# A change to a kernel

A Trainium2 kernel in raw Bass. Each change is traced through the code before it is run; then its result is given, and at the end why.

## The inputs

From the reference program:

~~~python
D_MODEL = 1024
BATCH = 1
SEQ = 256
DEPTH = 2
N_MIXERS = 4
ROPE_THETA = 500000.0
NORM_EPS = 1e-6
QBLK = 128
NEG_INF = -1e30
POS_BIG = 1e30
D_FF = ((-(-8 * D_MODEL // 3) + 255) // 256) * 256
NSA_HEAD_DIM = 64
NSA_HEADS = D_MODEL // NSA_HEAD_DIM
NSA_KV_HEADS = 4
CMP_LEN = 32
CMP_STRIDE = 16
CMP_HIDDEN = 4 * NSA_HEAD_DIM
SEL_LEN = 64
SEL_TOP = 16
NSA_WIN = 512
MLA_HEADS = 16
MLA_NOPE = 64
MLA_ROPE = 32
MLA_V = 64
MLA_Q_LORA = 768
MLA_KV_LORA = 256
SWA_HEADS = 16
SWA_KV_HEADS = 2
SWA_HEAD_DIM = 64
SWA_WIN = 128
DIFF_HEAD_DIM = 64
DIFF_HEADS = D_MODEL // (2 * DIFF_HEAD_DIM)
kernel_name = "hybrid_nsa_mla_swa_diff_interleaved"
~~~

The reference program's inputs, by name, type and shape:

~~~text
x: float32 [1, 256, 1024]
positions: int32 [1, 256]
ln_mix_pre: float32 [2, 1024]
ln_mix_post: float32 [2, 1024]
ln_ffn_pre: float32 [2, 1024]
ln_ffn_post: float32 [2, 1024]
ffn_w_gate: float32 [2, 1024, 2816]
ffn_w_up: float32 [2, 1024, 2816]
ffn_w_down: float32 [2, 2816, 1024]
nsa_w_in: float32 [1, 1024, 2608]
nsa_cmp_pe_k: float32 [1, 32, 64]
nsa_cmp_w1_k: float32 [1, 2048, 256]
nsa_cmp_w2_k: float32 [1, 256, 64]
nsa_cmp_pe_v: float32 [1, 32, 64]
nsa_cmp_w1_v: float32 [1, 2048, 256]
nsa_cmp_w2_v: float32 [1, 256, 64]
nsa_w_out: float32 [1, 1024, 1024]
mla_w_in: float32 [1, 1024, 1056]
mla_q_norm: float32 [1, 768]
mla_kv_norm: float32 [1, 256]
mla_w_q_up: float32 [1, 768, 1536]
mla_w_kv_up: float32 [1, 256, 2048]
mla_w_out: float32 [1, 1024, 1024]
swa_w_in: float32 [0, 1024, 1280]
swa_sinks: float32 [0, 16]
swa_w_out: float32 [0, 1024, 1024]
diff_w_in: float32 [0, 1024, 3072]
diff_lam_q1: float32 [0, 64]
diff_lam_k1: float32 [0, 64]
diff_lam_q2: float32 [0, 64]
diff_lam_k2: float32 [0, 64]
diff_subln: float32 [0, 128]
diff_w_out: float32 [0, 1024, 1024]
~~~

## The kernel

This version passes the check below. Parts that the changes do not touch are left out, as marked.

~~~python
import math
from contextlib import ExitStack
import concourse.bass as bass
from concourse import mybir
from concourse.alu_op_type import AluOpType as ALU
F32 = mybir.dt.float32
F32R = mybir.dt.float32r
I32 = mybir.dt.int32
ACT = mybir.ActivationFunctionType
AX = mybir.AxisListType
P = 128
SEQ, D, F = 256, 1024, 2816
T = SEQ // P
# ... lines 14 to 16 left out
HD = 64
HEADS = 16
QUAD = 4
TURNS = HEADS // QUAD
UNITS = T * QUAD
KVW = 256
CMP_STRIDE, CMP_LEN = 16, 32
NCMP = SEQ // CMP_STRIDE - 1
CROWS = QUAD * NCMP
CK = CMP_LEN * HD // P
GATES = 3 * HEADS
NOPE, ROPE = 64, 32
# ... lines 29 to 33 left out
SLOT = 2048
# ... lines 35 to 38 left out
def two_pi_parts():
    parts, rest = [], TWO_PI
    for _ in range(3):
        unit = 2.0 ** (math.floor(math.log2(rest)) - 7)
        part = math.floor(rest / unit) * unit
# ... lines 44 to 52 left out
NSA_OUT = NSA_Q1 + 3 * (TURNS - 1)
# ... lines 54 to 60 left out
class Tally:
    def __init__(self, eng, sem):
        self.eng, self.sem, self.n = eng, sem, 0
    def link(self, ins):
        ins.then_inc(self.sem, 1)
        self.n += 1
        self.eng.wait_ge(self.sem, self.n)
def trunk(nc, x, positions, inv_freq, gains, lat_gain, nsa_w_in, pe_k, pe_v, w1_k, w1_v, w2_k, w2_v, nsa_w_out,
          mla_w_in, w_q_up, w_kv_up, mla_w_out, w_gate_up, w_down, out):
    with ExitStack() as ctx:
# ... lines 71 to 73 left out
        def sem(name):
            if name not in sems:
                sems[name] = ctx.enter_context(nc.semaphore(name))
            return sems[name]
# ... lines 78 to 120 left out
        blockmask = sb("blockmask", [P, QUAD])
# ... lines 122 to 142 left out
        w2 = w2_.rearrange("p (v c n) -> p v c n", v=2, c=2)
        vbd = vbd_.rearrange("p (g n) -> p g n", g=TURNS)
# ... lines 145 to 147 left out
        hidcT_rep = hidcT_[:, 2 * CROWS:].rearrange("p (c g i n) -> p c g i n", c=2, g=TURNS, i=QUAD)
# ... lines 149 to 165 left out
        bank = [ctx.enter_context(nc.psum_tensor(f"bank{i}", [P, 512], F32)) for i in range(8)]
        def rows(w, c0, n, cols):
            return w[c0 * P:(c0 + n) * P, cols].rearrange("(c p) n -> p c n", p=P)
# ... lines 169 to 172 left out
        def home(n):
            for first in (FFN0, MLA_IN, FFN1):
                if first <= n < first + 2:
                    return more_hi[n - first], more_lo[n - first]
            if n in (NSA_OUT, MLA_OUT + 3):
                return part_hi, part_lo
            s = (n - 1) % 3 if NSA_OUT < n < NSA_OUT + 4 else n % 3
            return w_hi[s], w_lo[s]
# ... lines 181 to 192 left out
        def split_hi(act, n, width, turn=None, part=None):
            s, (hi, _), cols = n % 3, home(n), piece(width, part)
            if part != 1:
                act.wait_ge(loaded[s], 16 * (n // 3 + 1) if turn is None else turn * 16 + 16 * (n // 3 + 1))
                if turn is not None:
                    act.wait_ge(weights_used, at(n, turn, -2))
                elif n in (FFN0, FFN0 + 1):
                    act.wait_ge(sem("nsa_out"), T * TURNS + 1)
                elif n in (FFN1, FFN1 + 1):
                    act.wait_ge(sem("mla_out"), T * TURNS + 1)
                elif n >= 3:
                    act.wait_ge(weights_used, used_before(n))
            ins = act.activation(hi[:, cols], raw[s][:, cols], ACT.Copy)
            if part != 0:
                ins.then_inc(hi_ready, 1)
        def split_lo(dve, n, width, turn=None, part=None):
            s, (hi, lo), cols = n % 3, home(n), piece(width, part)
            if part != 1:
                dve.wait_ge(hi_ready, at(n, turn, 1))
            ins = dve.tensor_tensor(lo[:, cols], raw[s][:, cols], hi[:, cols].bitcast(F32), ALU.subtract)
            if part != 0:
                ins.then_inc(lo_ready, 1)
        def take(pe, n, turn=None):
            pe.wait_ge(lo_ready, at(n, turn, 1))
# ... lines 217 to 220 left out
        def project(pe, n, dst, chunks, width, first=0, total=KC, base=0, ts=range(T), done=True):
            hi, lo = home(n)
            for c in range(chunks):
                for t in ts:
                    tok = slice(t * P, (t + 1) * P)
# ... lines 226 to 232 left out
        def project_down(pe, n, stat_hi, stat_lo, t, chunks=range(2), stop=False):
            hi, lo = home(n)
            for c in chunks:
                for half in range(2):
                    at_ = c * D + half * 512
# ... lines 238 to 241 left out
        def wait_used(eng, n, turn=None):
# ... lines 243 to 265 left out
        def post_root(tally, s, t, n):
# ... lines 267 to 271 left out
            for half in range(2):
# ... lines 273 to 277 left out
                ins = act.activation(squares, acc(s, t, half)[:], ACT.Square, accum_out=stat(s, t, 4 + half))
                if t == 0 and half == 0:
                    ins.then_inc(sem("half_squared"), 1)
# ... lines 281 to 289 left out
        def gained(dve, s, t, n):
# ... lines 291 to 296 left out
            for half in ((1, 0) if t == 0 else (0, 1)):
# ... lines 298 to 300 left out
                dve.tensor_tensor(u[:, t, cols], acc(s, t, half)[:], gain[:, g, cols],
                                  ALU.mult).then_inc(sem(f"gained{s}"), 1)
        inverted, inverses = [0], {}
        def invert(tally, root_, total, width, rest=EPS, done=None):
# ... lines 305 to 312 left out
            ins = dve.tensor_tensor(root_, root_, b, ALU.mult)
            if done is None:
                tally.link(ins)
            else:
                ins.then_inc(done, 1)
# ... lines 318 to 322 left out
        def post_norm(tally, s, t, go_on=True):
            dve = tally.eng
            dve.wait_ge(sem(f"gained{s}"), 2 * t + 2)
            for half in range(2):
                cols = slice(half * 512, (half + 1) * 512)
                dve.scalar_tensor_tensor(h[:, t, cols], u[:, t, cols], stat(s, t, 7), h[:, t, cols],
                                         ALU.mult, ALU.add).then_inc(sem(f"h_ready{s}"), 1)
# ... lines 330 to 332 left out
        def pre_norm(dve, s, t, half):
            wait_gain(dve, 2 * s)
            cols = slice(half * 512, (half + 1) * 512)
            dve.tensor_tensor(u[:, t, cols], h[:, t, cols], gain[:, 2 * s % 4, cols],
                              ALU.mult).then_inc(sem(f"u_ready{s}"), 1)
# ... lines 338 to 416 left out
        def piece_lo(dve, s, j):
            dst, src = piece_views(j, act_lo)
            hi, _ = piece_views(j, act_hi)
            dve.wait_ge(sem(f"o{s}_hi"), j + 1)
            dve.tensor_tensor(dst, src, hi.bitcast(F32), ALU.subtract).then_inc(sem(f"o{s}_lo"), 1)
# ... lines 422 to 425 left out
        def rope(tally, view, half, c, s, shape, last_sem=None):
# ... lines 427 to 439 left out
            tally.link(dve.tensor_tensor(tmp(0), x1, c, ALU.mult))
            tally.link(dve.tensor_tensor(tmp(1), x2, s, ALU.mult))
            tally.link(dve.tensor_tensor(tmp(2), x2, c, ALU.mult))
            tally.link(dve.tensor_tensor(tmp(3), x1, s, ALU.mult))
            tally.link(dve.tensor_tensor(x1, tmp(0), tmp(1), ALU.subtract))
            ins = dve.tensor_tensor(x2, tmp(2), tmp(3), ALU.add)
            if last_sem is None:
                tally.link(ins)
            else:
                ins.then_inc(last_sem, 1)
        def heads_table(tab, heads, step):
            a = tab[:, 0:T, 0:16:step]
            return a.unsqueeze(2).to_broadcast([P, T, heads, 16 // step])
        block = ctx.enter_context(nc.Block())
        @block.sync
        def _(sp):
            def load(n, src, turn=None):
                s = n % 3
                if n >= 3:
                    sp.wait_ge(lo_ready, at(n, turn, -2))
                chunks, width = src.shape[1], src.shape[2]
                dst = raw[s][:, 0:chunks * width].rearrange("p (c n) -> p c n", c=chunks)
                sp.dma_start(dst, src).then_inc(loaded[s], 16)
            def load_ffn(base, layer):
                def gate_up(n, j, half, turn=None):
                    load(n, rows(w_gate_up[layer], 4 * half, 4, bass.ds(j * 2 * FB, 2 * FB)), turn)
                def down(n, j, turn=None):
                    load(n, w_down[layer][bass.ds(j * FB, FB), :].rearrange("(c p) n -> p c n", p=P), turn)
# ... lines 468 to 474 left out
            def block_cols(lo, n):
                return slice(lo, lo + n)
            sp.dma_start(h[:, 0, :], x[0:P, :]).then_inc(sem("x_loaded0"), 16)
            sp.dma_start(gain[:, 0, :], gains[0:1, :].to_broadcast([P, D])).then_inc(sem("first_gain_loaded"), 16)
            for b in range(3):
                for half in range(2):
                    load(NSA_KV + 2 * b + half, rows(nsa_w_in, 4 * half, 4, block_cols(D + 512 * b, 512)))
                    if b == 0 and half == 0:
                        sp.dma_start(h[:, 1, :], x[P:2 * P, :]).then_inc(sem("x_loaded1"), 16)
            load(NSA_GATES, rows(nsa_w_in, 0, KC, block_cols(D + 6 * KVW, GATES)))
            for first, w in ((NSA_W1K, w1_k), (NSA_W1V, w1_v)):
                for half in range(2):
                    load(first + half, rows(w, 8 * half, 8, block_cols(0, 256)))
            def load_q(n, cols, turn=None):
                for k in range(3):
                    load(n + k, rows(nsa_w_in, 3 * k, (3, 3, 2)[k], cols), turn)
            load_q(NSA_Q0, block_cols(0, KVW))
# ... lines 492 to 498 stand in the diff
                    load(MLA_IN + 2 * b + half, rows(mla_w_in, 4 * half, 4, block_cols(512 * b, 512)))
            load(MLA_IN + 4, rows(mla_w_in, 0, KC, block_cols(D, ROPE)))
            def load_up(n, q_cols, kv_cols, turn=None):
                for k in range(2):
                    load(n + k, rows(w_q_up, 3 * k, 3, q_cols), turn)
                load(n + 2, rows(w_kv_up, 0, KVC, kv_cols), turn)
            load_up(MLA_UP0, block_cols(0, QUAD * DK), block_cols(0, QUAD * 2 * HD))
            with sp.Fori(0, TURNS - 1) as turn:
                load_up(MLA_UP1, bass.ds((turn + 1) * (QUAD * DK), QUAD * DK),
                        bass.ds((turn + 1) * (QUAD * 2 * HD), QUAD * 2 * HD), turn)
            for m in range(4):
                load(MLA_OUT + m, rows(mla_w_out, 4 * (m // 2), 4, block_cols(512 * (m % 2), 512)))
            load_ffn(FFN1, 1)
            for t in range(T):
                for half in range(2):
                    sp.wait_ge(sem("h_ready3"), 2 * t + half + 1)
                    cols = slice(half * 512, (half + 1) * 512)
# ... lines 516 to 518 left out
        def _(pool):
            pool.memset(eps[:], EPS).then_inc(sem("eps"), 1)
            pool.dma_start(pos_i[:], positions).then_inc(sem("pos_loaded"), 16)
            pool.dma_start(invf[:], inv_freq.to_broadcast([P, 16])).then_inc(sem("pos_loaded"), 16)
# ... lines 523 to 526 left out
            def load_gain(i, layer):
                pool.dma_start(gain[:, i, :], gains[4 * layer + i:4 * layer + i + 1, :].to_broadcast([P, D])) \
# ... lines 529 to 531 left out
            for v, w in enumerate((w2_k, w2_v)):
                pool.dma_start(w2[:, v, :, :], w.rearrange("(c p) n -> p c n", p=P)).then_inc(sem("w2_loaded"), 16)
# ... lines 534 to 536 left out
            pool.memset(blockmask[:], 1.0).then_inc(sem("masks0"), 1)
            pool.wait_ge(sem("masks0"), 4)
            pool.affine_select(out=mask[:, P:SEQ], in_=mask[:, P:SEQ], compare_op=ALU.is_ge, fill=NEG, base=0,
                               pattern=[[-1, P]], channel_multiplier=1).then_inc(sem("masks"), 1)
            for t in range(T):
                base = t * P - (CMP_LEN - 1)
                pool.affine_select(out=cmask[:, t, :], in_=cmask[:, t, :], compare_op=ALU.is_ge, fill=NEG, base=base,
                                   pattern=[[-CMP_STRIDE, NCMP]], channel_multiplier=1).then_inc(sem("masks"), 1)
                pool.affine_select(out=anyvalid[:, t:t + 1], in_=anyvalid[:, t:t + 1], compare_op=ALU.is_ge,
                                   fill=0.0, base=base, pattern=[[0, 1]],
                                   channel_multiplier=1).then_inc(sem("masks"), 1)
            pool.affine_select(out=blockmask[:], in_=blockmask[:], compare_op=ALU.is_ge, fill=0.0, base=0,
                               pattern=[[-NCMP, QUAD]], channel_multiplier=1).then_inc(sem("blockmask0"), 1)
            pool.wait_ge(sem("blockmask0"), 1)
            pool.affine_select(out=blockmask[:], in_=blockmask[:], compare_op=ALU.is_ge, fill=0.0, base=NCMP - 1,
                               pattern=[[NCMP, QUAD]], channel_multiplier=-1).then_inc(sem("masks"), 1)
            for a in (qT[:], kT, kcT, cT, vbd):
                pool.memset(a, 0.0).then_inc(sem("padded"), 1)
            pool.wait_ge(sem("padded"), 5)
            pool.memset(c2T[0][HD:P, :, SEQ - 1:SEQ], 0.0).then_inc(sem("padded"), 1)
            pool.wait_ge(sem("padded"), 6)
# ... lines 558 to 560 left out
            for i, used in enumerate(("u_ready0", "h_ready0", "u_ready1", "h_ready1")):
                pool.wait_ge(sem(used), 2 * T)
                load_gain(i, 1)
                if i == 1:
                    pool.dma_start(lat_g[:], lat_gain.to_broadcast([P, D])).then_inc(sem("lat_gain_loaded"), 16)
        @block.tensor
        def _(pe):
# ... lines 568 to 577 left out
            def ffn(base, s, turned):
# ... lines 579 to 614 left out
                take(pe, n + 2)
# ... lines 616 to 621 left out
            def first_block(s, n, turned=0):
                for b in range(turned, 2):
                    turn_half(s, 0, b)
                for t in range(T):
                    for k in range(KC):
                        if k % 4 == 0:
                            pe.wait_ge(sem(f"u{s}_lo"), 2 * t + k // 4 + 1)
                            if t == 0:
                                take(pe, n + k // 4)
# ... lines 631 to 634 left out
                        (hi, lo), c, tok = home(n + k // 4), k % 4, slice(t * P, (t + 1) * P)
                        last = product(pe, bank[t][:], act_hi[:, k, tok], act_lo[:, k, tok],
                                       hi[:, c * 512:(c + 1) * 512], lo[:, c * 512:(c + 1) * 512],
# ... lines 638 to 644 left out
            def scores(m, unit):
                nsa = m == "nsa"
                branches, rows_ = (2, P) if nsa else (1, DK)
                turn, n = divmod(unit, UNITS)
                t, i = divmod(n, QUAD)
                if i == 0:
                    pe.wait_ge(sem(f"{m}_qT"), turn * T * 2 + 2 * (t + 1))
                    if not nsa:
                        pe.wait_ge(sem("mla_kT"), turn * T * 2 + 2 * (t + 1))
                keys = (t + 1) * P
                q = queries[m][turn % 2][0:rows_, i, t * P:(t + 1) * P]
                dst = bank[n % 2][:, 0:branches * keys]
                if nsa:
                    k = kT[0:rows_, turn, :].rearrange("p (b s) -> p b s", b=2)[:, :, 0:keys]
                    dst = dst.rearrange("p (b s) -> p b s", b=2)
                else:
                    k = mkT[0:rows_, turn % 2, i, 0:keys]
                pe.matmul(dst, q, k, start=True, stop=True).then_inc(sem(f"{m}_scores"), 1)
            def values(m, unit):
                nsa = m == "nsa"
# ... lines 665 to 670 stand in the diff
                    for kt in range(t + 1):
                        p = pT[:, n % 2, (b * (t + 1) + kt) * P:(b * (t + 1) + kt + 1) * P]
                        if nsa:
                            v = vsw[:, kt, b, turn * HD:(turn + 1) * HD]
                        else:
                            v = mv[:, kt, turn * KVW + i * HD:turn * KVW + (i + 1) * HD]
                        last = pe.matmul(bank[4 if t == 0 else 7][:, b * KVW + i * HD:b * KVW + (i + 1) * HD],
                                         p, v, start=kt == 0, stop=kt == t)
                last.then_inc(sem(f"{m}_values"), 1)
            def cmp_scores(turn):
                if turn > 0:
                    pe.wait_ge(sem("cmp_taken"), turn * T)
                for t in range(T):
                    for i in range(QUAD):
                        at_ = t * 64 + i * NCMP
                        last = pe.matmul(bank[5][:, at_:at_ + NCMP], queries["nsa"][turn % 2][:, i, t * P:(t + 1) * P],
                                         kcT[:, turn * NCMP:(turn + 1) * NCMP], start=True, stop=True)
                last.then_inc(sem("cmp_scores"), 1)
            def cmp_turn(turn):
                pe.wait_ge(sem("cmp_exp"), turn + 1)
                for t in range(T):
                    last = pe.transpose(bank[5][0:CROWS, (1 + t) * P:(2 + t) * P], cs[:, t, 0:CROWS], ident[:])
                last.then_inc(sem("cmp_turned"), 1)
            def cmp_values(turn):
                pe.wait_ge(sem("cmp_probsT"), turn + 1)
                for t in range(T):
                    last = pe.matmul(bank[5][:, t * KVW:(t + 1) * KVW], cT[:, t * P:(t + 1) * P], vbd[:, turn, :], start=True,
                                     stop=True)
                last.then_inc(sem("cmp_values"), 1)
            def attend(m, turn, fill):
                nsa = m == "nsa"
                branches = 2 if nsa else 1
                def turn_probs(n):
                    t, i = divmod(n, QUAD)
                    if turn < TURNS - 1 and 2 <= n < (6 if nsa else UNITS):
                        pe.wait_ge(sem(f"{m}_qT"), (turn + 1) * T * 2 + min(n - 1, 4))
                        if n > 5:
                            pe.wait_ge(sem("mla_kT"), (turn + 1) * T * 2 + n - 5)
                    if turn < TURNS - 1:
                        turn_next(m, turn + 1, n)
                    pe.wait_ge(sem(f"{m}_exp"), turn * UNITS + n + 1)
                    for b in range(branches * (t + 1)):
                        last = pe.transpose(bank[2 + n % 2][:, b * P:(b + 1) * P],
                                            places[m][(turn * UNITS + n) % 3][:, b * P:(b + 1) * P], ident[:])
                    last.then_inc(sem(f"{m}_turned"), 1)
                for n in range(UNITS):
                    unit = turn * UNITS + n
                    pe.wait_ge(sem(f"{m}_masked"), unit + 1)
                    if unit + 2 < TURNS * UNITS:
                        scores(m, unit + 2)
                    fill(n, 0)
                    turn_probs(n)
                    fill(n, 1)
                    if unit > 0:
                        values(m, unit - 1)
                    if nsa:
                        if n == 3:
                            cmp_scores(turn)
                        if n == 5:
                            cmp_turn(turn)
                        if n == 6:
                            cmp_values(turn)
                    fill(n, 2)
# ... lines 734 to 764 left out
            def kv_block(b):
                for half in range(2):
                    take(pe, NSA_KV + 2 * b + half)
# ... lines 768 to 771 left out
            for v in range(2):
                for t in range(T):
                    for g in range(4):
                        src = kvc[:, t, (v * 4 + g) * 2 * HD:(v * 4 + g + 1) * 2 * HD]
# ... lines 776 to 782 left out
            def compress(v, n, dst):
                for half in range(2):
                    take(pe, n + half)
                    hi, lo = home(n + half)
                    for c in range(8):
                        k = 8 * half + c
                        last = product(pe, dst, blk_hi[:, k, :], blk_lo[:, k, :], hi[:, c * 256:(c + 1) * 256],
                                       lo[:, c * 256:(c + 1) * 256], k == 0, k == CK - 1)
                    last.then_inc(weights_used, 1)
            compress(0, NSA_W1K, bank[1][0:CROWS, 0:256])
            pe.wait_ge(sem("ks_roped"), 1)
            pe.wait_ge(sem("c2T_v"), 1)
            for b in range(2):
                for t in range(T):
                    for g in range(QUAD):
                        lo = b * KVW + g * HD
                        last = pe.transpose(bank[(3, 4, 5, 0)[2 * b + t]][0:HD, g * P:(g + 1) * P],
                                            kstage[:, t, lo:lo + HD], ident[:])
# ... lines 801 to 803 left out
            compress(1, NSA_W1V, bank[7][0:CROWS, 0:256])
            def turn_hidc(v):
                pe.wait_ge(sem("gelu_done"), v + 1)
                for c in range(2):
                    last = pe.transpose(bank[2 + v][:, c * 64:c * 64 + CROWS], hidc[0:CROWS, v, c * P:(c + 1) * P],
                                        ident[0:CROWS, 0:CROWS])
# ... lines 810 to 812 left out
            project_rows(NSA_Q0, [bank[6][:, t * KVW:(t + 1) * KVW] for t in range(T)], [3, 3, 2], KVW)
            pe.wait_ge(sem("kT_out"), 1)
            turn_hidc(1)
            pe.wait_ge(sem("hidcT_out"), 1)
            pe.wait_ge(sem("w2_loaded"), 32)
            pe.wait_ge(sem("kT_out"), 4)
# ... lines 819 to 831 stand in the diff
                    tile, c = divmod(k, 3)
                    if t == 0 and c == 0:
                        take(pe, first + tile)
                    (hi, lo), tok, cols = home(first + tile), slice(t * P, (t + 1) * P), slice(c * KVW, (c + 1) * KVW)
                    last = product(pe, bank[6][:, t * KVW:(t + 1) * KVW], act_hi[:, k, tok], act_lo[:, k, tok],
                                   hi[:, cols], lo[:, cols], k == 0, k == KC - 1)
                    if j == 2 * KC - 1:
# ... lines 839 to 855 stand in the diff
                        first = (0, 3, 6, 8, 12, 16)[n - 1]
                        some = (2, 2, 1, 2, 2)[n - 1]
# ... lines 858 to 865 stand in the diff
            def wait_lo(pe, s, j):
                pe.wait_ge(sem(f"o{s}_lo"), j + 1)
            def early_output(n, m, s, turn):
                first = {"nsa": ((3, 0, 0), (4, 0, 1), (5, 0, 2), (6, 0, 3)),
                         "mla": ((3, 0, 0), (3, 0, 1), (4, 0, 2), (4, 0, 3), (5, 1, 0), (5, 1, 1), (6, 1, 2), (6, 1, 3))}[m]
                then = {"nsa": ((2, 0, 4), (3, 0, 5), (6, 1, 0), (7, 1, 1), (7, 1, 2), (7, 1, 3)),
                        "mla": ((2, 0, 4), (3, 0, 5), (4, 1, 4), (5, 1, 5))}[m]
                def fill(step, at_):
                    if turn == TURNS - 2 and step == (0 if m == "nsa" else 1) and at_ == 1:
# ... lines 875 to 877 left out
                    if turn == TURNS - 1 and step == 0 and at_ == 0:
                        pe.wait_ge(sem(f"{m}_out"), T * (TURNS - 2) + 2)
                        turn_piece(pe, s, 1)
                    if turn == TURNS - 1 and step == 1 and at_ == 1:
                        wait_lo(pe, s, 1)
                    if turn == TURNS - 1 and step == 7 and at_ == 2:
                        pe.wait_ge(sem(f"{m}_out"), T * (TURNS - 1) + 2)
                        turn_piece(pe, s, 2)
                        turn_piece(pe, s, 3)
                    if at_ == 2:
# ... lines 888 to 894 stand in the diff
                                    wait_lo(pe, s, 1)
                                out_product(n, s, 0, k, half)
                return fill
            def output(n, m, s):
                values(m, TURNS * UNITS - 1)
                take(pe, n + 3)
# ... lines 901 to 916 left out
                turn_half(s + 1, 0, 0)
                wait_lo(pe, s, 4)
                for half in range(2):
                    for k in range(4, KC):
                        last = out_product(n, s, 1, k, half)
# ... lines 922 to 929 stand in the diff
                attend("nsa", turn, early_output(NSA_OUT, "nsa", 0, turn))
            output(NSA_OUT, "nsa", 0)
            ffn(FFN0, 1, 2)
            first_block(2, MLA_IN)
            def turn_latents(t, b):
# ... lines 935 to 942 left out
            take(pe, MLA_IN + 2)
# ... lines 944 to 946 left out
            take(pe, MLA_IN + 3)
            project(pe, MLA_IN + 3, [bank[2][:], bank[3][:]], 4, 512, 4)
            take(pe, MLA_IN + 4)
# ... lines 950 to 954 left out
            def up_part(n, width, c, first, total, base, done, dst=(5, 6)):
                for t in range(T):
                    (hi, lo), k, tok, cols = home(n), first + c, slice(t * P, (t + 1) * P), slice(c * width, (c + 1) * width)
                    last = product(pe, bank[dst[t]][:, 0:width], lat_hi[:, base + k, tok], lat_lo[:, base + k, tok],
                                   hi[:, cols], lo[:, cols], k == 0, k == total - 1)
                if done:
                    last.then_inc(weights_used, 1)
            def up_q(first, k):
                tile, c = divmod(k, 3)
                if c == 0:
                    take(pe, first + tile)
                up_part(first + tile, QUAD * DK, c, 3 * tile, QC, 0, c == 2)
            def up_kv(first, c, dst=(5, 6)):
                if c == 0:
                    take(pe, first + 2)
# ... lines 970 to 1014 left out
        def _(act):
# ... lines 1016 to 1058 left out
            def attend(m, turn, first=None, splits=None):
# ... lines 1060 to 1062 left out
                def exps(unit):
# ... lines 1064 to 1066 left out
                    act.wait_ge(sem(f"{m}_masked"), unit + 1)
                    for b in range(branches):
                        v = places[m][unit % 3][:, b * keys:(b + 1) * keys]
                        ins = act.activation(v, v, ACT.Exp, bias=nmax[:, unit % 3, b:b + 1], scale=scale,
                                             accum_out=rsum[:, t, i, b + 1:b + 2])
                    ins.then_inc(sem(f"{m}_exp"), 1)
# ... lines 1073 to 1075 left out
                def probs(n):
                    t = n // QUAD
                    width = branches * (t + 1) * P
                    act.wait_ge(sem(f"{m}_turned"), turn * UNITS + n + 1)
                    copy(pT[:, n % 2, 0:width], bank[2 + n % 2][:, 0:width]).then_inc(sem(f"{m}_probsT"), 1)
                def cmp_probs():
                    act.wait_ge(sem("cmp_turned"), turn + 1)
                    copy(cT[0:CROWS, :], bank[5][0:CROWS, P:3 * P]).then_inc(sem("cmp_probsT"), 1)
# ... lines 1084 to 1171 left out
            for t in range(T):
                act.wait_ge(sem("c_turned"), t + 1)
                src = bank[6 + t][:].rearrange("p (g s) -> p g s", g=4)
                copy(c2T[0][0:HD, :, t * P:(t + 1) * P], src[0:HD]).then_inc(sem("c2T_k_half"), 1)
# ... lines 1176 to 1193 left out
            act.wait_ge(sem("padded"), 6)
            for k in range(2):
                act.wait_ge(sem("k_turned"), k + 1)
                copy(kT[0:HD, :, k * P:(k + 1) * P], bank[(3, 4)[k]][0:HD, :].rearrange("p (g s) -> p g s", g=QUAD)) \
                    .then_inc(sem("kT_out"), 1)
            act.activation(hidc[0:CROWS, 0, :], bank[1][0:CROWS, 0:256], ACT.Gelu_apprx_tanh) \
# ... lines 1200 to 1203 left out
            copy(hidcT, bank[2][:, 0:128].rearrange("p (c n) -> p c n", c=2)[:, :, 0:CROWS]) \
                .then_inc(sem("hidcT_out"), 1)
            wait_used(act, NSA_W1V + 1)
            split_hi(act, 13, 2 * KVW)
            act.activation(hidc[0:CROWS, 1, :], bank[7][0:CROWS, 0:256], ACT.Gelu_apprx_tanh) \
# ... lines 1209 to 1211 left out
            for c in range(2):
                src = bank[3][:, c * 64:c * 64 + CROWS].rearrange("p (g n) -> p g n", g=TURNS)
                copy(hidcT_rep[:, c], src.unsqueeze(2).to_broadcast([P, TURNS, QUAD, NCMP])) \
                    .then_inc(sem("hidcT_out"), 1)
# ... lines 1216 to 1223 left out
            copy(kcT[0:HD, :], bank[5][0:HD, 0:CROWS]).then_inc(sem("kcT_out"), 1)
            q_out("nsa", 1, NSA_Q1 + 2)
            def splits_0(n):
                if n < 2:
                    split_hi(act, NSA_Q1 + 4 + n, (3, 2)[n] * KVW)
                if n in (6, 7):
                    split_hi(act, NSA_Q1 + n, 3 * KVW)
# ... lines 1231 to 1243 stand in the diff
            split_hi(act, NSA_Q1 + 3, 3 * KVW)
            attend("nsa", 0, NSA_Q1 + 3, splits_0)
            attend("nsa", 1, NSA_Q1 + 6, splits_1)
            attend("nsa", 2, None, splits_2)
            attend("nsa", 3, None, splits_3)
            output_norm_ffn(0, NSA_OUT, FFN0)
# ... lines 1250 to 1304 left out
            def splits_0(n):
# ... lines 1306 to 1314 left out
            def splits_2(n):
                if n in (1, 2):
                    split_hi(act, MLA_OUT + 1, SLOT, part=n - 1)
                if n in (4, 5):
                    split_hi(act, MLA_OUT + 2, SLOT, part=n - 4)
# ... lines 1320 to 1332 left out
        def _(dve):
# ... lines 1334 to 1372 left out
            def masked(m, unit):
                nsa = m == "nsa"
                branches = 2 if nsa else 1
                scale = SEL_SCALE if nsa else MLA_SCALE
                n = unit % UNITS
                t, i = divmod(n, QUAD)
                keys = (t + 1) * P
                dve.wait_ge(sem(f"{m}_scores"), unit + 1)
                dve.memset(waited[:], 0.0)
                for b in range(branches):
                    ins = dve.tensor_tensor_reduce(places[m][unit % 3][:, b * keys:(b + 1) * keys],
                                                   bank[n % 2][:, b * keys:(b + 1) * keys],
                                                   mask[:, SEQ - keys:SEQ], 1.0, NEG * 2, ALU.add, ALU.max,
                                                   smax[:, unit % 3, b:b + 1])
                chain.link(ins)
                dve.tensor_scalar(nmax[:, unit % 3, 0:branches], smax[:, unit % 3, 0:branches], -scale, None,
                                  ALU.mult).then_inc(sem(f"{m}_masked"), 1)
            def cmp_masked(turn):
                dve.wait_ge(sem("cmp_scores"), turn + 1)
                src = bank[5][:, 0:T * 64].rearrange("p (t n) -> p t n", t=T)[:, :, 0:CROWS]
                chain.link(dve.tensor_tensor(c4, src.rearrange("p t (i n) -> p t i n", i=QUAD),
                                             cmask[:].unsqueeze(2).to_broadcast([P, T, QUAD, NCMP]), ALU.add))
                chain.link(dve.tensor_reduce(cmax, c4, AX.X, ALU.max))
                dve.tensor_tensor(c4, c4, cmax.unsqueeze(3).to_broadcast([P, T, QUAD, NCMP]), ALU.subtract) \
                    .then_inc(sem("cmp_masked"), 1)
            def out_factors(m, turn, t):
                dve.wait_ge(sem(f"{m}_exp"), turn * UNITS + QUAD * (t + 1))
# ... lines 1400 to 1407 left out
                chain.link(dve.tensor_tensor(f, f, gates[:, t, turn * 3 * QUAD:(turn + 1) * 3 * QUAD], ALU.mult))
                chain.link(dve.tensor_scalar(fac[:, t, :, 0], fac[:, t, :, 0], anyvalid[:, t:t + 1], None, ALU.mult))
            def by_head(a):
                return a.rearrange("p (i n) -> p i n", i=QUAD)
            def factor(t, b):
                return fac[:, t, :, b:b + 1].to_broadcast([P, QUAD, HD])
            def taken(m, turn, t):
                o = bank[4 if t == 0 else 7]
                dve.wait_ge(sem(f"{m}_values"), turn * UNITS + QUAD * (t + 1))
                if m == "mla":
                    dve.tensor_tensor(by_head(u[:, t, turn * KVW:(turn + 1) * KVW]), by_head(o[:, 0:KVW]), factor(t, 1),
                                      ALU.mult).then_inc(sem("mla_out"), 1)
                    return
                f = fac[:, t, :, 1:3].rearrange("p i b -> p b i").unsqueeze(3).to_broadcast([P, 2, QUAD, HD])
                dve.tensor_tensor(o_tmp[:, 0:2, :].rearrange("p b (i n) -> p b i n", i=QUAD),
                                  o[:].rearrange("p (b i n) -> p b i n", b=2, i=QUAD), f, ALU.mult) \
                    .then_inc(sem("nsa_taken"), 1)
            def out_cmp(m, turn, t):
# ... lines 1426 to 1428 left out
                dve.tensor_tensor(by_head(o_tmp[:, 2, :]), by_head(bank[5][:, t * KVW:(t + 1) * KVW]), factor(t, 0),
                                  ALU.mult).then_inc(sem("cmp_taken"), 1)
            def out_sum(m, turn, t):
                if m == "mla":
                    return
                dve.wait_ge(sem("nsa_taken"), turn * T + t + 1)
                chain.link(dve.tensor_tensor(o_tmp[:, 0, :], o_tmp[:, 0, :], o_tmp[:, 1, :], ALU.add))
# ... lines 1436 to 1445 stand in the diff
                            out_sum(m, turn - 1, 0)
                        if n == 2:
                            out_factors(m, turn - 1, 1)
                        if n == 3:
                            taken(m, turn - 1, 1)
                            out_cmp(m, turn - 1, 1)
                        if n == 4:
                            out_sum(m, turn - 1, 1)
                    if nsa and n == 4:
                        cmp_masked(turn)
                    if n == 6:
                        out_factors(m, turn, 0)
                        taken(m, turn, 0)
                    if turn == TURNS - 1 and n == 7:
                        out_cmp(m, turn, 0)
                        out_sum(m, turn, 0)
                    if turn < TURNS - 2 and n == (7 if nsa else 5):
                        rotate(m, turn + 2)
                    if turn == TURNS - 2 and n == (2 if nsa else 3):
                        piece_lo(dve, s, 0)
                    if turn == TURNS - 1 and n == 2:
                        piece_lo(dve, s, 1)
                    splits(n)
# ... lines 1469 to 1490 left out
            for t in range(T):
                ins = dve.tensor_scalar(stat(0, t, 2), pre_scale(0, t), -1.0, None, ALU.mult)
                ins.then_inc(sem("gate_scale"), 1)
# ... lines 1494 to 1496 left out
            chain.link(dve.tensor_tensor(a0, pos_f[:].unsqueeze(2).to_broadcast([P, T + 1, 16]),
# ... lines 1498 to 1508 left out
            dve.tensor_scalar(a1, a2, -1.0, math.pi / 2, ALU.mult, ALU.add).then_inc(sem("angles"), 1)
# ... lines 1510 to 1513 left out
            def block_sum(v):
                src = c2T[v]
                starts = src[:, :, 0:CMP_STRIDE * NCMP].rearrange("p g (n l) -> p l g n", l=CMP_STRIDE)
                for half in range(2):
                    part = src[:, :, CMP_STRIDE * half:CMP_STRIDE * (half + NCMP)] \
                        .rearrange("p g (n l) -> p l g n", l=CMP_STRIDE)[:, 0:CMP_STRIDE:2]
                    dst = blkf[:, half * 8 * CROWS:(half + 1) * 8 * CROWS].rearrange("p (c g n) -> p c g n", c=8, g=4)
                    pe_ = peT[:, v, 8 * half:8 * half + 8].unsqueeze(2).unsqueeze(3).to_broadcast([P, 8, 4, NCMP])
                    ins = dve.tensor_tensor(dst, part, pe_, ALU.add)
                ins.then_inc(sem("blk_sum"), 1)
# ... lines 1524 to 1533 left out
            for t in range(T):
                dve.wait_ge(sem("c_turned"), T + t + 1)
                src = bank[t][:].rearrange("p (g s) -> p g s", g=4)
                dve.tensor_copy(c2T[1][0:HD, :, t * P:(t + 1) * P], src[0:HD])
                skip = 1 if t == 0 else 0
                dve.tensor_copy(c2T[1][HD:P, :, t * P + skip - 1:(t + 1) * P - 1], src[HD:P, :, skip:]) \
# ... lines 1540 to 1544 left out
            view = kstage.rearrange("p t (i n) -> p t i n", n=HD)
# ... lines 1546 to 1556 left out
            dve.wait_ge(sem("padded"), 6)
            for k in range(2, 4):
                dve.wait_ge(sem("k_turned"), k + 1)
                dve.tensor_copy(kT[0:HD, :, k * P:(k + 1) * P],
                                bank[(5, 0)[k - 2]][0:HD, :].rearrange("p (g s) -> p g s", g=QUAD)) \
                    .then_inc(sem("kT_out"), 1)
            split_lo(dve, 11, 3 * KVW)
            split_lo(dve, 12, 3 * KVW)
            split_lo(dve, 13, 2 * KVW)
            rotate("nsa", 0)
            split_lo(dve, NSA_Q1, 3 * KVW)
            split_lo(dve, NSA_Q1 + 1, 3 * KVW)
# ... lines 1569 to 1606 stand in the diff
            output_norm_ffn("nsa", 0, NSA_OUT, FFN0)
            ffn(FFN0, 1)
            split_lo(dve, MLA_IN + 1, SLOT)
            boundary_dve(chain, 1, FFN0 + 3 * STEPS - 1)
            split_lo(dve, MLA_IN + 2, SLOT)
            split_lo(dve, MLA_IN + 3, SLOT)
            dve.wait_ge(sem("lat_gain_loaded"), 16)
            def latents_gained(t, b):
                dve.wait_ge(sem("lat_squared"), 2 * b + t + 1)
                dve.tensor_tensor(lat[:, t, 512 * b:512 * (b + 1)], bank[2 * b + t][:], lat_g[:, 512 * b:512 * (b + 1)],
                                  ALU.mult).then_inc(sem("lat_ready"), 1)
# ... lines 1618 to 1632 left out
            for t in range(T):
                for part, width in enumerate((QLAT, KVLAT)):
# ... lines 1635 to 1637 left out
                    dve.tensor_tensor(lat_root(t, part), lat_root(t, part), pre_scale(2, t),
                                      ALU.mult).then_inc(sem("lat_inverted"), 1)
            dve.wait_ge(sem("lat_out"), T)
            rope(chain, lat[:, :, D:D + ROPE], 16, cos[:, 0:T, :], sin[:, 0:T, :], [T, 16])
            for t in range(T):
                for a in range(2):
                    ins = dve.tensor_copy(mk[:, a, t, :, NOPE:],
                                          lat[:, t, D:D + ROPE].unsqueeze(1).to_broadcast([P, QUAD, ROPE]))
            ins.then_inc(sem("mla_out"), 1)
# ... lines 1647 to 1653 left out
            def splits_0(n):
# ... lines 1655 to 1661 left out
            def splits_2(n):
                if n in (0, 1):
                    split_lo(dve, MLA_OUT, SLOT, part=n)
                if n in (4, 5):
                    split_lo(dve, MLA_OUT + 1, SLOT, part=n - 4)
                if n == 7:
                    split_lo(dve, MLA_OUT + 2, SLOT, part=0)
# ... lines 1669 to 1721 left out
~~~

## The check

Each version is built for the chip and then run in the instruction-level simulator with its race detector on. The run must end, and the outputs must be finite and agree with the reference within bounds. A version can fail by a data race, a semaphore race, a deadlock, NaN or inf, wrong values, a read of memory that it has not written, or a refusal by the build. The simulator fills memory that was never written with NaN and refuses most reads of bytes that still belong to an earlier tile. The race detector takes semaphore waits and drains, with what follows from them, as order. Queue order serves between TensorE's matmuls and transposes, except in the row-tile case below; on another engine it does not order a compute instruction's write after an earlier compute instruction's read, whatever the distance. It also counts as data races, when nothing orders them, two engines on one PSUM bank and 32-partition quadrant, reads included; two matmuls from different row tiles of one tiling mode into one bank and quadrant; and two Pool instructions in which different Q7 cores both read or both write the same 16 partitions, the cores being counted from each operand's start partition. A wait on an engine's compute instruction covers its earlier compute instructions. Most reads of SBUF or PSUM bytes last written under another tensor's name are refused, padding included.

## Change 1, to the kernel above

~~~diff
--- before.py
+++ after.py
@@ -492,7 +492,7 @@
             with sp.Fori(0, TURNS - 1) as turn:
                 load_q(NSA_Q1, bass.ds((turn + 1) * KVW, KVW), turn)
             for m in range(4):
-                load(NSA_OUT + m, rows(nsa_w_out, 4 * (m // 2), 4, block_cols(512 * (m % 2), 512)))
+                load(NSA_OUT + m, rows(nsa_w_out, 4 * (m % 2), 4, block_cols(512 * (m // 2), 512)))
             load_ffn(FFN0, 0)
             for b in range(2):
                 for half in range(2):
@@ -665,6 +665,8 @@
                 turn, n = divmod(unit, UNITS)
                 t, i = divmod(n, QUAD)
                 pe.wait_ge(sem(f"{m}_probsT"), unit + 1)
+                if nsa and unit == QUAD:
+                    pe.wait_ge(sem("nsa_out"), 1)
                 if i == 0 and turn > 0:
                     pe.wait_ge(sem("nsa_taken" if nsa else "mla_out"), turn * T + t - (1 if nsa else 0))
                 for b in range(2 if nsa else 1):
@@ -819,13 +821,14 @@
             for c in range(2):
                 last = pe.matmul(bank[4][0:CROWS, 0:HD], hidcT[:, c, :], w2[:, 0, c, :], start=c == 0, stop=c == 1)
             last.then_inc(sem("kcmp_done"), 1)
-            pe.wait_ge(sem("hidcT_out"), 3)
-            for g in range(TURNS):
-                for c in range(2):
-                    rep = hidcT_rep[:, c, g, :, :].rearrange("p i n -> p (i n)")
-                    last = pe.matmul(bank[7][0:CROWS, g * HD:(g + 1) * HD], rep, w2[:, 1, c, :], start=c == 0,
-                                     stop=c == 1)
-            last.then_inc(sem("vcmp_done"), 1)
+            def block_values():
+                pe.wait_ge(sem("hidcT_out"), 3)
+                for g in range(TURNS):
+                    for c in range(2):
+                        rep = hidcT_rep[:, c, g, :, :].rearrange("p i n -> p (i n)")
+                        last = pe.matmul(bank[7][0:CROWS, g * HD:(g + 1) * HD], rep, w2[:, 1, c, :], start=c == 0,
+                                         stop=c == 1)
+                last.then_inc(sem("vcmp_done"), 1)
             def q_part(first, products):
                 for j in products:
                     t, k = divmod(j, KC)
@@ -839,17 +842,22 @@
                         last.then_inc(weights_used, 3)
             pe.wait_ge(sem("nsa_roped"), 1)
             for part in range(4):
+                if part == 2:
+                    pe.wait_ge(sem("hidcT_out"), 3)
                 turn_queries("nsa", 0, part, bank[2 + part // 2][:, part % 2 * 256:part % 2 * 256 + 256])
             pe.wait_ge(sem("nsa_q_out"), T)
             q_part(NSA_Q1, range(KC))
             pe.wait_ge(sem("kcmp_roped"), 1)
             pe.transpose(bank[5][0:HD, 0:CROWS], kcs[0:CROWS, :], ident[0:CROWS, 0:CROWS]).then_inc(sem("kcmp_turned"), 1)
+            pe.wait_ge(sem("padded"), 6)
+            scores("nsa", 0)
+            scores("nsa", 1)
             q_part(NSA_Q1, range(KC, 2 * KC))
-            pe.wait_ge(sem("nsa_out"), 1)
             pe.wait_ge(sem("kcT_out"), 1)
-            pe.wait_ge(sem("padded"), 6)
             def q_fill(turn):
                 def fill(n, at_):
+                    if turn == 0 and at_ == 0 and n == 0:
+                        block_values()
                     if at_ == 0 and n == 1:
                         pe.wait_ge(sem("nsa_q_out"), (turn + 2) * T)
                     if 1 <= n <= 5 and at_ in (0, 2):
@@ -858,8 +866,10 @@
                         last = (3, 6, 8, 12, 16)[n - 1]
                         q_part(NSA_Q1 + 3 * turn + 3, range(first, first + some) if at_ == 0 else range(first + some, last))
                 return fill
+            def out_tile(n, half, k):
+                return n + (2 * half + k // 4 if n == NSA_OUT else half + 2 * (k // 4))
             def out_product(n, s, t, k, half):
-                (hi, lo), tok = home(n + half + 2 * (k // 4)), slice(t * P, (t + 1) * P)
+                (hi, lo), tok = home(out_tile(n, half, k)), slice(t * P, (t + 1) * P)
                 cols = slice(k % 4 * 512, (k % 4 + 1) * 512)
                 return product(pe, acc(s, t, half)[:], act_hi[:, k, tok], act_lo[:, k, tok], hi[:, cols],
                                lo[:, cols], k == 0, k == KC - 1)
@@ -888,7 +898,7 @@
                         for step_, half, k in first if turn == TURNS - 2 else then:
                             if step_ == step:
                                 if k % 4 == 0:
-                                    take(pe, n + half + 2 * (k // 4))
+                                    take(pe, out_tile(n, half, k))
                                 if k == 0:
                                     wait_lo(pe, s, 0)
                                 if k == 4:
@@ -922,8 +932,6 @@
                     last.then_inc(weights_used, 1)
                     if half == 0:
                         turn_half(s + 1, 0, 1)
-            scores("nsa", 0)
-            scores("nsa", 1)
             for turn in range(TURNS - 2):
                 attend("nsa", turn, q_fill(turn))
             for turn in range(TURNS - 2, TURNS):
@@ -1231,13 +1239,13 @@
             def splits_1(n):
                 if n == 0:
                     split_hi(act, NSA_Q1 + 8, 2 * KVW)
+                if n in (2, 3):
+                    split_hi(act, NSA_OUT, SLOT, part=n - 2)
+            def splits_2(n):
                 if n in (3, 4):
-                    split_hi(act, NSA_OUT, SLOT, part=n - 3)
-            def splits_2(n):
-                if n in (1, 2):
-                    split_hi(act, NSA_OUT + 1, SLOT, part=n - 1)
-                if n in (4, 5):
-                    split_hi(act, NSA_OUT + 2, SLOT, part=n - 4)
+                    split_hi(act, NSA_OUT + 1, SLOT, part=n - 3)
+                if n in (6, 7):
+                    split_hi(act, NSA_OUT + 2, SLOT, part=n - 6)
             def splits_3(n):
                 if n in (3, 4):
                     split_hi(act, NSA_OUT + 3, SLOT, part=n - 3)
@@ -1436,10 +1444,11 @@
                 dve.wait_ge(sem("cmp_taken"), turn * T + t + 1)
                 dve.tensor_tensor(u[:, t, turn * KVW:(turn + 1) * KVW], o_tmp[:, 0, :], o_tmp[:, 2, :], ALU.add) \
                     .then_inc(sem("nsa_out"), 1)
-            def attend(m, turn, splits):
+            def attend(m, turn, splits, early=0):
                 nsa, s = m == "nsa", 0 if m == "nsa" else 2
                 for n in range(UNITS):
-                    masked(m, turn * UNITS + n)
+                    if n >= early:
+                        masked(m, turn * UNITS + n)
                     if turn > 0:
                         if n == 0:
                             out_cmp(m, turn - 1, 0)
@@ -1569,38 +1578,43 @@
             dve.wait_ge(sem("kcmp_done"), 1)
             chain.link(dve.tensor_copy(kcs[0:CROWS, :], bank[4][0:CROWS, 0:HD]))
             rope(chain, kcs[0:CROWS, :], 8, cos[0:CROWS, T, 0:16:2], sin[0:CROWS, T, 0:16:2], [8], sem("kcmp_roped"))
-            dve.wait_ge(sem("vcmp_done"), 1)
-            dve.wait_ge(sem("masks"), 2 * T + 2)
-            for g in range(TURNS):
-                ins = dve.tensor_tensor(
-                    vbd[0:CROWS, g, :].rearrange("p (i n) -> p i n", i=QUAD),
-                    bank[7][0:CROWS, g * HD:(g + 1) * HD].unsqueeze(1).to_broadcast([CROWS, QUAD, HD]),
-                    blockmask[0:CROWS, :].unsqueeze(2).to_broadcast([CROWS, QUAD, HD]), ALU.mult)
-            ins.then_inc(sem("nsa_out"), 1)
-            dve.wait_ge(sem("masks"), 2 * T + 2)
             split_lo(dve, NSA_Q1 + 2, 2 * KVW)
+            masked("nsa", 0)
+            masked("nsa", 1)
+            masked("nsa", 2)
             rotate("nsa", 1)
+            def block_values():
+                dve.wait_ge(sem("vcmp_done"), 1)
+                dve.wait_ge(sem("masks"), 2 * T + 2)
+                for g in range(TURNS):
+                    ins = dve.tensor_tensor(
+                        vbd[0:CROWS, g, :].rearrange("p (i n) -> p i n", i=QUAD),
+                        bank[7][0:CROWS, g * HD:(g + 1) * HD].unsqueeze(1).to_broadcast([CROWS, QUAD, HD]),
+                        blockmask[0:CROWS, :].unsqueeze(2).to_broadcast([CROWS, QUAD, HD]), ALU.mult)
+                ins.then_inc(sem("nsa_out"), 1)
             def splits_0(n):
+                if n == 3:
+                    block_values()
                 if n in (0, 2, 3):
                     split_lo(dve, NSA_Q1 + 3 + (n + 1) // 2, (3, None, 3, 2)[n] * KVW)
             def splits_1(n):
                 if n < 3:
                     split_lo(dve, NSA_Q1 + 6 + n, (3, 3, 2)[n] * KVW)
-                if n == 7:
+                if n == 5:
                     split_lo(dve, NSA_OUT, SLOT, part=0)
             def splits_2(n):
-                if n == 0:
+                if n == 1:
                     split_lo(dve, NSA_OUT, SLOT, part=1)
-                if n in (4, 5):
-                    split_lo(dve, NSA_OUT + 1, SLOT, part=n - 4)
                 if n == 7:
-                    split_lo(dve, NSA_OUT + 2, SLOT, part=0)
+                    split_lo(dve, NSA_OUT + 1, SLOT, part=0)
             def splits_3(n):
-                if n == 0:
-                    split_lo(dve, NSA_OUT + 2, SLOT, part=1)
+                if n == 1:
+                    split_lo(dve, NSA_OUT + 1, SLOT, part=1)
+                if n in (3, 5):
+                    split_lo(dve, NSA_OUT + 2, SLOT, part=n // 4)
                 if n in (6, 7):
                     split_lo(dve, NSA_OUT + 3, SLOT, part=n - 6)
-            attend("nsa", 0, splits_0)
+            attend("nsa", 0, splits_0, 3)
             attend("nsa", 1, splits_1)
             attend("nsa", 2, splits_2)
             attend("nsa", 3, splits_3)
~~~

### Trace

1. The diff in order.
- Sync: `nsa_w_out` tile m takes rows `4*(m%2)` and columns `512*(m//2)`.
- `values`: new wait `nsa_out >= 1` at unit 4.
- PE: the `vcmp` matmuls (bank 7) become `block_values`, run in `q_fill(0)` at n=0, at_=0.
- PE: part 2 of `turn_queries` waits `hidcT_out >= 3`; `scores` 0 and 1 (banks 0, 1) move before the second `q_part`, with `padded`.
- `out_tile` picks the tile in `out_product` and the early `take`.
- ACT and DVE: splits of the first three NSA_OUT tiles move.
- DVE: `early=3`, `masked` 0..2 before `rotate("nsa", 1)`; its `block_values` moves to turn 0, n=3.

2. Weight mapping. New tile m holds half m//2 and k group m%2. `2 * half + k // 4` gives (0,0)→0, (0,4)→1, (1,0)→2, (1,4)→3, which agrees. MLA keeps rows m//2, columns m%2 and `half + 2 * (k // 4)`. `k % 4 * 512` and shape [4,512] are unchanged. Values are right.

3. Bank 3. `turn_hidc(1)` writes it and ACT copies it to `hidcT_rep`, raising `hidcT_out` to 3. The removed PE wait used to precede `turn_queries`; parts 2 and 3 write bank 3, and the new wait stands before part 2. Parts 0 and 1 use bank 2, whose copy gave `hidcT_out` 1, already waited. ACT's copies need only `turn_hidc(1)`, issued earlier, so no cycle appears.

4. Moved `scores`. Unit 0 writes bank 0: its last reader is DVE's `kT` copy of k=3, covered by `kT_out >= 4` (two ACT, two DVE increments). Unit 1 writes bank 1: the first gelu read it, and `turn_hidc(0)` waits `gelu_done`. Inputs: `kT` by the same wait, its zero rows by `padded >= 6`, `queries` by `nsa_qT >= 2` inside `scores`. The turn-0 query copies are not among DVE's printed lines, so they fall in ACT's left-out lines before `kcT_out`; nothing printed makes them wait for the second `q_part`.

5. Is `mask` ordered before `masked(0)`? Both `masks` waits that preceded attend are gone from there. DVE passes `dve.wait_ge(sem("padded"), 6)` before its `kT` copies. Pool issues those memsets after every `affine_select`, and a wait on an engine's compute instruction covers its earlier compute instructions. Closed, also for `blockmask` and the zeros of `vbd`.

6. Can `masked(2)` deadlock? It needs `nsa_scores` 3. PE issues `scores(2)` at attend n=0 after `masked` 1, the second `q_part` and `kcT_out`. The q_part takes tile NSA_Q1+2 in its first pass; DVE splits it after the kcmp rope and before `masked(0)`. The rope needs `kcmp_done`, earlier on PE. ACT's kcT copy needs the transpose already issued. `rotate("nsa", 1)` follows, and PE first demands `nsa_q_out >= 4` at fill n=1, past `scores(2)`. No cycle.

7. Slots. Units 0,1,2 use `places`, `smax` and `nmax` index 0,1,2. `masked(3)` reuses 0 after `nsa_scores` 4; PE issues `scores(3)` at n=1, after `turn_probs(0)` waited `nsa_exp` 1. `attend(..., 3)` skips n=0..2 exactly and resumes at 3. Whether `places` alias a buffer still live at that earlier time lies in left-out allocations.

8. Bank 7. PE `block_values` waits `hidcT_out` 3, so the second gelu's read is over. DVE reads at n=3 after `vcmp_done`. The next PE write there is `values(4)`, called at n=5; `unit == QUAD` waits `nsa_out >= 1`. DVE reaches it after `masked(3)`, whose scores came at PE n=1, so no cycle. Bank 4 for t=0 was read by DVE before `kcmp_roped`, already waited.

9. `vbd` reader: `cmp_values` at n=6 follows the n=5 wait on PE. `cT` needs nothing new. `kcT` is guarded by `kcT_out`, bank 5 likewise. `nsa_out` still gets 1 first, then `out_sum` increments from turn 1, so later targets hold.

10. Split schedule. Tiles run 11..13 for Q0, NSA_Q1 is 14, NSA_OUT is 23. ACT: 23 at turn 1 n=2,3; 24 at turn 2 n=3,4; 25 at n=6,7; 26 at turn 3 n=3,4. DVE: 23 at turn 1 n=5 and turn 2 n=1; 24 at turn 2 n=7 and turn 3 n=1; 25 at turn 3 n=3,5 (`n // 4` gives 0,1); 26 at n=6,7. Order is ascending on both. The closest gap, 2 steps (3→5), equals old 24's 2→4. PE takes 23 at turn 2 step 3, 24 at turn 3 step 2, 25 at step 6, 26 in `output`. Each follows DVE's finish.

11. Does 23 at ACT n=2 wait on more `weights_used` than at n=3? The counter moves by 3 at fill(5,2) of each q turn, so between n=2 and n=3 nothing changes. Load 26 needs `lo_ready` 24, reached at turn 2 n=1, before ACT needs it. Load 23 needs 21, given by DVE turn 1 n=0.

12. Homes. 24,25,26 sit in slots 2,0,1; FFN0 is 27, and tiles 27, 28 use `more_hi`. Tile 29 goes to slot 2, where 24 lived. Tile 24 now holds half 0, k 4..7, last read by the printed t=1 loop after `turn_half(s + 1, 0, 0)`, whose first increment is after that read. If the left-out part of `output` counts two increments for k 0..3 and `used_before(29)` asks only 25, ACT could overwrite slot 2 too early. Question: does ACT split 29 before a wait that covers the t=1 products? `used_before`, lines 901–916 and `output_norm_ffn` are left out, so no failure follows from printed lines.

13. Forecast. No printed line produces a fault; the moved waits are each replaced or covered. The riskiest new access is `values` on bank 7 against DVE's delayed read, closed by the `unit == QUAD` wait. Residual doubts are the slot-2 reuse of step 12 and the unseen aliasing of step 7; a failure there would be a data race. A pass is expected.

Verdict before the run: it passes the check (chance of passing: 66 in 100).

### Result

The version passed the check.

## Why change 1 passed

A near version failed with a data race:

~~~text
PsumBankConflict: PSUM bank conflict (core 0): PE WRITE(bank3) and the earlier Activation READ(bank3) both use PSUM bank 3, partitions 0-31, and nothing orders them: the earlier instruction is Activation instruction #56 and engine PE is only synchronized with Activation instructions through #54.
Prior Instruction I-3096 : ACT Activation out=[dt.float32@big_set+9384:[[10240, 128], [1, 240]]] in=[dt.float32@bank3_set+64:[[512, 128], [15, 4], [0, 4], [1, 15]], 0, 1, 0] func=ActivationFunctionType.Copy  update:S[hidcT_out]++1
[cut]
~~~

From that version to this one (the hunks that bear on the fault; 5 others are left out):

~~~diff
--- before.py
+++ after.py
@@ -843,4 +843,6 @@
             pe.wait_ge(sem("nsa_roped"), 1)
             for part in range(4):
+                if part == 2:
+                    pe.wait_ge(sem("hidcT_out"), 3)
                 turn_queries("nsa", 0, part, bank[2 + part // 2][:, part % 2 * 256:part % 2 * 256 + 256])
             pe.wait_ge(sem("nsa_q_out"), T)
~~~

The easiest place to break is PSUM bank 3. `turn_hidc(1)` writes it, and ACT copies it twice into `hidcT_rep`, which brings `hidcT_out` to 3. Parts 2 and 3 of `turn_queries` then overwrite bank 3. In the kernel before the change, PE waited `hidcT_out` 3 ahead of the `vcmp` matmuls and so ahead of `turn_queries`. Moving those matmuls into `block_values` carries that wait to turn 0 of attend, too late for bank 3. The added `if part == 2: pe.wait_ge(sem("hidcT_out"), 3)` restores it in time.

The near version lacks that line. Its message names a PE write of bank 3 against an ACT read of `bank3_set+64`, updating `hidcT_out`. Offset 64 is the c=1 copy, the one that makes the count 3. PE was synchronized only through ACT #54, and the read is #56. The part of the message shown does not print the PE instruction; part 2 of `turn_queries` is the first write of bank 3 after the missing wait.

The deciding rule, two engines on one PSUM bank and quadrant with nothing ordering them, is in the message, and the Trainium skill's PSUM page describes the same collision as a hardware error.

The other delayed access, DVE's read of bank 7, is held before `values` unit 4 by the `unit == QUAD` wait on `nsa_out`. Tile mapping and the loaded blocks of `nsa_w_out` change together.

The trace in hindsight. The forecast was right. Step 3 decided it: it found that the removed wait also guarded bank 3 and named the new line before part 2. Step 8 closed the bank 7 reuse with the `nsa_out` wait. The last step ranks bank 7 as the riskiest access, while the near run shows bank 3 failing; step 3 had already closed that one. Steps 7 and 12 left doubts resting on left-out lines: the aliasing of `places`, and tile 29 reusing the slot of tile 24. The pass settles both for the simulator's check only; nothing was run on a chip. Step 4 also relied on left-out ACT lines for the query copies.

To carry over. When a block of matmuls is moved later, list what its semaphore wait also protected, here ACT's reads of a PSUM bank that the instructions left behind overwrite, and check that a wait still stands before that first overwrite.
